# Ordering of the layer-1 multi-scale pooling: Pool/Vector window sums, TensorE pooling matmuls and the modulation-vector transposes around them

A Trainium2 kernel in raw Bass, reviewed for correctness before it was run.

## The reference

~~~python
import jax, jax.numpy as jnp
from jax import lax
import numpy as np
D_MODEL = 1024
BATCH = 1
SEQ = 128
DEPTH = 2
DEC_BATCH = 1
DEC_SEQ = 256
PAST_LEN = 128
GRID_W = 64
N_MIXERS = 2
N_HEADS = 16
N_KV_HEADS = 4
HEAD_DIM = D_MODEL // N_HEADS
Q_PER_KV = N_HEADS // N_KV_HEADS
ROPE_THETA = 10000.0
Q_BLOCK = 128
POOL_WINDOWS = (2, 4, 8, 16)
N_POOL_GROUPS = len(POOL_WINDOWS)
POOL_GROUP_DIM = D_MODEL // N_POOL_GROUPS
N_EXPERT_GROUPS = 4
EXPERTS_PER_GROUP = 8
N_EXPERTS = N_EXPERT_GROUPS * EXPERTS_PER_GROUP
TOP_K_IN_GROUP = 2
D_EXPERT = D_MODEL // 4
N_ATTN_LAYERS = (DEPTH + N_MIXERS - 1) // N_MIXERS
N_POOL_LAYERS = DEPTH // N_MIXERS
N_MOD = 6
EPS = 1e-6
kernel_name = "hybrid_diffusion_gqa_pool_hmoe_step"
F32 = jnp.float32
def rms_norm(x, g):
    xf = x.astype(F32)
    y = xf * lax.rsqrt(jnp.mean(xf * xf, axis=-1, keepdims=True) + EPS)
    return (y * g.astype(F32)).astype(x.dtype)
def ada_modulation(cond, w, b):
    m = jax.nn.silu(cond) @ w + b
    m = m.reshape(cond.shape[0], 1, N_MOD, D_MODEL)
    return tuple(m[:, :, i] for i in range(N_MOD))
def modulate(x, g, shift, scale):
    return rms_norm(x, g) * (1.0 + scale) + shift
def grid_rope_tables(length):
    rows = length // GRID_W
    row = jnp.broadcast_to(jnp.arange(rows, dtype=F32)[:, None], (rows, GRID_W)).reshape(-1)
    col = jnp.broadcast_to(jnp.arange(GRID_W, dtype=F32)[None, :], (rows, GRID_W)).reshape(-1)
    axis_dim = HEAD_DIM // 2
    inv_freq = jnp.power(ROPE_THETA, -jnp.arange(0, axis_dim, 2, dtype=F32) / axis_dim)
    ang = jnp.concatenate([row[:, None] * inv_freq, col[:, None] * inv_freq], axis=-1)
    return jnp.cos(ang), jnp.sin(ang)
def apply_grid_rope(x, cos, sin):
    B, L, n, _ = x.shape
    quarter = HEAD_DIM // 4
    xs = x.astype(F32).reshape(B, L, n, 2, 2, quarter)
    x1 = xs[..., 0, :]
    x2 = xs[..., 1, :]
    c = cos.reshape(1, L, 1, 2, quarter)
    s = sin.reshape(1, L, 1, 2, quarter)
    out = jnp.stack([x1 * c - x2 * s, x2 * c + x1 * s], axis=-2)
    return out.reshape(x.shape).astype(x.dtype)
def qkv_projection(h, w_qkv, q_g, k_g):
    B, L, _ = h.shape
    qkv = h @ w_qkv
    nq = N_HEADS * HEAD_DIM
    nk = N_KV_HEADS * HEAD_DIM
    q = qkv[..., :nq].reshape(B, L, N_HEADS, HEAD_DIM)
    k = qkv[..., nq:nq + nk].reshape(B, L, N_KV_HEADS, HEAD_DIM)
    v = qkv[..., nq + nk:].reshape(B, L, N_KV_HEADS, HEAD_DIM)
    return rms_norm(q, q_g), rms_norm(k, k_g), v
def block_attention(q, k, v):
    B, L, _, _ = q.shape
    nb = L // Q_BLOCK
    qb = q.reshape(B, nb, Q_BLOCK, N_KV_HEADS, Q_PER_KV, HEAD_DIM).transpose(1, 0, 2, 3, 4, 5)
    kf = k.astype(F32)
    vf = v.astype(F32)
    scale = HEAD_DIM ** -0.5
    def one_block(qblk):
        s = jnp.einsum('bqkgd,bskd->bkgqs', qblk.astype(F32), kf) * scale
        p = jax.nn.softmax(s, axis=-1)
        return jnp.einsum('bkgqs,bskd->bqkgd', p, vf).astype(v.dtype)
    o = lax.map(one_block, qb)
    return o.transpose(1, 0, 2, 3, 4, 5).reshape(B, L, N_HEADS * HEAD_DIM)
def attn_mixer_context(h, w_qkv, q_g, k_g, w_o):
    q, k, v = qkv_projection(h, w_qkv, q_g, k_g)
    o = block_attention(q, k, v)
    return o @ w_o, k, v
def attn_mixer_latent(h, k_ctx, v_ctx, w_qkv, q_g, k_g, w_o):
    q, k, v = qkv_projection(h, w_qkv, q_g, k_g)
    cos, sin = grid_rope_tables(h.shape[1])
    q = apply_grid_rope(q, cos, sin)
    k = apply_grid_rope(k, cos, sin)
    k_all = jnp.concatenate([k_ctx.astype(k.dtype), k], axis=1)
    v_all = jnp.concatenate([v_ctx.astype(v.dtype), v], axis=1)
    o = block_attention(q, k_all, v_all)
    return o @ w_o
def multi_scale_pool(h, w_pool, scale):
    B, L, D = h.shape
    hf = h.astype(F32)
    csum = jnp.concatenate([jnp.zeros((B, 1, D), F32), jnp.cumsum(hf, axis=1)], axis=1)
    csum = csum.reshape(B, L + 1, N_POOL_GROUPS, POOL_GROUP_DIM)
    win = jnp.array(POOL_WINDOWS, dtype=jnp.int32)
    left = win // 2
    right = win - left - 1
    t = jnp.arange(L, dtype=jnp.int32)[:, None]
    lo = jnp.maximum(t - left, 0)
    hi = jnp.minimum(t + right + 1, L)
    gi = jnp.arange(N_POOL_GROUPS)[None, :]
    window_sum = csum[:, hi, gi] - csum[:, lo, gi]
    mean = window_sum / (hi - lo).astype(F32)[None, :, :, None]
    diff = mean - hf.reshape(B, L, N_POOL_GROUPS, POOL_GROUP_DIM)
    out = jnp.einsum('blgc,gcd->blgd', diff, w_pool.astype(F32)).reshape(B, L, D)
    return (out * scale.astype(F32)).astype(h.dtype)
def hierarchical_moe(h, w_group, w_expert, w_gate, w_up, w_down):
    B, L, D = h.shape
    x = h.reshape(B * L, D)
    xf = x.astype(F32)
    group_logits = xf @ w_group.astype(F32)
    group_prob = jax.nn.softmax(group_logits, axis=-1)
    g_idx = jnp.argmax(group_logits, axis=-1)
    g_w = jnp.take_along_axis(group_prob, g_idx[:, None], axis=1)[:, 0]
    exp_logits = jnp.einsum('td,gde->tge', xf, w_expert.astype(F32))
    sel = jnp.take_along_axis(exp_logits, g_idx[:, None, None], axis=1)[:, 0]
    top_logit, top_j = lax.top_k(sel, TOP_K_IN_GROUP)
    weights = g_w[:, None] * jax.nn.softmax(top_logit, axis=-1)
    e_idx = g_idx[:, None] * EXPERTS_PER_GROUP + top_j
    combine = jnp.sum(jax.nn.one_hot(e_idx, N_EXPERTS, dtype=F32) * weights[..., None], axis=1)
    a = jnp.einsum('td,edf->tef', x, w_gate)
    b = jnp.einsum('td,edf->tef', x, w_up)
    hid = jax.nn.silu(a) * b * combine[:, :, None].astype(x.dtype)
    y = jnp.einsum('tef,efd->td', hid, w_down)
    return y.reshape(B, L, D)
def setup_inputs(seed: int = 0) -> dict:
    key = jax.random.key(seed)
    ks = jax.random.split(key, 24)
    def nrm(k, shape, s):
        return jax.random.normal(k, shape, F32) * s
    dq = (N_HEADS + 2 * N_KV_HEADS) * HEAD_DIM
    return {
        "x_prompt": nrm(ks[0], (BATCH, SEQ, D_MODEL), 1.0),
        "x_sample": nrm(ks[1], (DEC_BATCH, DEC_SEQ, D_MODEL), 1.0),
        "c": nrm(ks[2], (DEC_BATCH, D_MODEL), 1.0),
        "cache_k": nrm(ks[3], (DEC_BATCH, N_ATTN_LAYERS, PAST_LEN, N_KV_HEADS, HEAD_DIM), 1.0),
        "cache_v": nrm(ks[4], (DEC_BATCH, N_ATTN_LAYERS, PAST_LEN, N_KV_HEADS, HEAD_DIM), 1.0),
        "c_ctx": nrm(ks[5], (D_MODEL,), 1.0),
        "norm_mix_g": 1.0 + nrm(ks[6], (DEPTH, D_MODEL), 0.02),
        "norm_ffn_g": 1.0 + nrm(ks[7], (DEPTH, D_MODEL), 0.02),
        "ada_w": nrm(ks[8], (DEPTH, D_MODEL, N_MOD * D_MODEL), D_MODEL ** -0.5),
        "ada_b": nrm(ks[9], (DEPTH, N_MOD * D_MODEL), 0.02),
        "attn_w_qkv": nrm(ks[10], (N_ATTN_LAYERS, D_MODEL, dq), D_MODEL ** -0.5),
        "attn_q_norm": 1.0 + nrm(ks[11], (N_ATTN_LAYERS, HEAD_DIM), 0.02),
        "attn_k_norm": 1.0 + nrm(ks[12], (N_ATTN_LAYERS, HEAD_DIM), 0.02),
        "attn_w_o": nrm(ks[13], (N_ATTN_LAYERS, N_HEADS * HEAD_DIM, D_MODEL), (N_HEADS * HEAD_DIM) ** -0.5),
        "pool_w": nrm(ks[14], (N_POOL_LAYERS, N_POOL_GROUPS, POOL_GROUP_DIM, POOL_GROUP_DIM), POOL_GROUP_DIM ** -0.5),
        "pool_scale": 1.0 + nrm(ks[15], (N_POOL_LAYERS, D_MODEL), 0.1),
        "moe_w_group": nrm(ks[16], (DEPTH, D_MODEL, N_EXPERT_GROUPS), D_MODEL ** -0.5),
        "moe_w_expert": nrm(ks[17], (DEPTH, N_EXPERT_GROUPS, D_MODEL, EXPERTS_PER_GROUP), D_MODEL ** -0.5),
        "moe_w_gate": nrm(ks[18], (DEPTH, N_EXPERTS, D_MODEL, D_EXPERT), D_MODEL ** -0.5),
        "moe_w_up": nrm(ks[19], (DEPTH, N_EXPERTS, D_MODEL, D_EXPERT), D_MODEL ** -0.5),
        "moe_w_down": nrm(ks[20], (DEPTH, N_EXPERTS, D_EXPERT, D_MODEL), D_EXPERT ** -0.5),
    }
def reference(x_prompt, x_sample, c, cache_k, cache_v, c_ctx, norm_mix_g, norm_ffn_g, ada_w, ada_b,
              attn_w_qkv, attn_q_norm, attn_k_norm, attn_w_o, pool_w, pool_scale,
              moe_w_group, moe_w_expert, moe_w_gate, moe_w_up, moe_w_down):
    x = x_prompt
    cond_ctx = c_ctx[None, :]
    new_k_list = []
    new_v_list = []
    for l in range(DEPTH):
        sh1, sc1, g1, sh2, sc2, g2 = ada_modulation(cond_ctx, ada_w[l], ada_b[l])
        h = modulate(x, norm_mix_g[l], sh1, sc1)
        if l % N_MIXERS == 0:
            a = l // N_MIXERS
            m, k, v = attn_mixer_context(h, attn_w_qkv[a], attn_q_norm[a], attn_k_norm[a], attn_w_o[a])
            new_k_list.append(k)
            new_v_list.append(v)
        else:
            p = l // N_MIXERS
            m = multi_scale_pool(h, pool_w[p], pool_scale[p])
        x = x + g1 * m
        h = modulate(x, norm_ffn_g[l], sh2, sc2)
        x = x + g2 * hierarchical_moe(h, moe_w_group[l], moe_w_expert[l], moe_w_gate[l],
                                      moe_w_up[l], moe_w_down[l])
    y_prompt = x
    new_k = jnp.stack(new_k_list, axis=1)
    new_v = jnp.stack(new_v_list, axis=1)
    x = x_sample
    for l in range(DEPTH):
        sh1, sc1, g1, sh2, sc2, g2 = ada_modulation(c, ada_w[l], ada_b[l])
        h = modulate(x, norm_mix_g[l], sh1, sc1)
        if l % N_MIXERS == 0:
            a = l // N_MIXERS
            m = attn_mixer_latent(h, cache_k[:, a], cache_v[:, a], attn_w_qkv[a], attn_q_norm[a],
                                  attn_k_norm[a], attn_w_o[a])
        else:
            p = l // N_MIXERS
            m = multi_scale_pool(h, pool_w[p], pool_scale[p])
        x = x + g1 * m
        h = modulate(x, norm_ffn_g[l], sh2, sc2)
        x = x + g2 * hierarchical_moe(h, moe_w_group[l], moe_w_expert[l], moe_w_gate[l],
                                      moe_w_up[l], moe_w_down[l])
    y_sample = x
    return (y_prompt, y_sample, new_k, new_v)
_drawn_inputs = setup_inputs
def setup_inputs(seed=0):
    import zlib
    import numpy as np
    out = dict(_drawn_inputs(seed))
    spreads = {}
    factors = {'attn_q_norm': 3.36}
    for name, (base, spread) in spreads.items():
        noise = np.random.default_rng([zlib.crc32(name.encode()), seed]).standard_normal(out[name].shape)
        drawn = base * np.exp(spread * noise) if base else spread * noise
        out[name] = __import__('jax').numpy.asarray(drawn.astype(out[name].dtype))
    for name, factor in factors.items():
        out[name] = (out[name] * factor).astype(out[name].dtype)
    return out
~~~

## The kernel before

This version failed with a data race:

~~~text
RaceCondition: Single-core race (core 0)
WRITE(adaw) without proper synchronization with prior op READ(adaw) which is Pool instruction #162, but this WRITE is only synchronized with Pool instructions through #161.
Prior Instruction I-877 :  PL TensorTensor wait:S[sums2_order]>=4 out=[dt.float32@adaw_set+152:[[8192, 128], [416, 2], [1, 256]]] in=[dt.float32@adaw_set+4311:[[8192, 128], [416, 2], [1, 256]], dt.float32@adaw_set+152:[[8192, 128], [416, 2], [1, 256]]] op=AluOpType.subtract  update:S[diff2_ready]++1
Current Instruction I-880 :  PL TensorTensor wait:S[s_pool]>=32 out=[dt.float32@adaw_set+4160:[[8192, 128], [416, 2], [1, 415]]] in=[dt.float32@adaw_set+832:[[8192, 128], [416, 2], [1, 415]], dt.float32@adaw_set+833:[[8192, 128], [416, 2], [1, 415]]] op=AluOpType.add  update:S[sums2_order]++1
~~~

Parts that the change does not touch are left out, as marked.

~~~python
from contextlib import ExitStack
import numpy as np
import concourse.bass as bass
from concourse import mybir
F32 = mybir.dt.float32
U32 = mybir.dt.uint32
ALU = mybir.AluOpType
ACT = mybir.ActivationFunctionType
AX = mybir.AxisListType
P = 128
D = 1024
KD = D // P
NTOK = 384
TT = NTOK // P
CTX = 128
HEADS, KVH, HD = 16, 4, 64
QKV = (HEADS + 2 * KVH) * HD
NORMED = (HEADS + KVH) * HD
KEYS = 512
NE, NG, EPG = 32, 4, 8
FE = 256
EPS = 1e-6
SCALE = HD ** -0.5
TC = 64
EXTRA = (2 * NTOK - 1) // TC
NT = NE + EXTRA
RING = 4
NBUF = 4
ACH = 512
NCH = 6 * D // ACH
NONE = 4096.0
NMOD = 6 * KD
CONDS = ((0, 0, CTX), (1, CTX, NTOK))
_COLS = {}
# ... lines 35 to 40 left out
NCONST = _n
WINDOWS = (2, 4, 8, 16)
PADW = 8 + CTX + 16 + (NTOK - CTX) + 8
SEGS = ((0, 8, CTX), (CTX, 8 + CTX + 16, NTOK - CTX))
# ... lines 45 to 79 left out
class Chain:
    def __init__(self, eng, sem, n=0):
        self.eng, self.sem, self.n = eng, sem, n
    def __call__(self, ins):
        self.n += 1
        ins.then_inc(self.sem, 1)
        self.eng.wait_ge(self.sem, self.n)
def build(nc, x_prompt, x_sample, c, cache_k, cache_v, c_ctx, norm_mix_g, norm_ffn_g, ada_w, ada_b,
          attn_w_qkv, attn_q_norm, attn_k_norm, attn_w_o, pool_w, pool_scale, moe_w_group, moe_w_expert,
          moe_w_in, moe_w_out, consts, counts, y_prompt, y_sample, new_k, new_v,
          rows_dram, x_dram):
    with ExitStack() as ctx:
        def sb(name, shape, dt=F32):
            return ctx.enter_context(nc.sbuf_tensor(name, shape, dt))
        def sem(name):
            return ctx.enter_context(nc.semaphore(name))
# ... lines 96 to 99 left out
        xtok = sb("xtok", [P, TT, D])
        qkv = sb("qkv", [P, TT, QKV])
        con = sb("con", [P, NCONST])
        rowsA = sb("rowsA", [56, P])
        rowsB = sb("rowsB", [96, P])
        gains = sb("gains", [P, 56])
        bias = sb("bias", [P, 2, NMOD])
        condT = sb("condT", [P, KD, 32])
        adas = sb("adas", [P, 4, ACH])
        mods = sb("mods", [P, 2, NMOD, 2])
        wr = sb("wr", [P, 2, KD, NG + NE])
        qg = sb("qg", [P, 2, HD])
        ss = sb("ss", [P, 64])
        rt = sb("rt", [P, 640])
        wts = sb("wts", [P, 2, TT])
        gidx = sb("gidx", [P, NT], U32)
        sidx = sb("sidx", [P, NT, 2], U32)
        wm = sb("wm", [P, NT, 2])
        wcur = sb("wcur", [P, 2, 2])
        dg = sb("dg", [P, TT, P])
        gcur = sb("gcur", [P, NBUF], U32)
        scur = sb("scur", [P, 2, 2], U32)
        extra_e = sb("extra_e", [1, EXTRA + 1], U32)
        def C(name):
            a, w = _COLS[name]
            return con[:, a:a + w]
        ident, ones, upper = C("ident"), C("ones"), C("upper")
        low = ring[:, 0:2, :].rearrange("p a b -> p (a b)")
        wqkv = [low[:, n * KD * 512:(n + 1) * KD * 512].rearrange("p (k n) -> p k n", k=KD) for n in range(3)]
        qT = low[:, 0:KD * NTOK].rearrange("p (k t) -> p k t", k=KD)
        cache = low[:, KD * NTOK:KD * NTOK + 2 * KVH * HD].rearrange("p (a n) -> p a n", a=2)
        o = KD * 512
        kT = low[:, o:o + KVH * KEYS].rearrange("p (h t) -> p h t", h=KVH)
        o += KVH * KEYS
        probsT = low[:, o:o + 2 * 3 * 512].rearrange("p (a k t) -> p a k t", a=2, k=3)
        o += 2 * 3 * 512
        probs = low[:, o:o + 4 * 2 * NTOK].rearrange("p (u j t) -> p u j t", u=4, j=2)
        high = ring[:, 2:4, :].rearrange("p a b -> p (a b)")
        wo = high[:, 0:KD * D].rearrange("p (k n) -> p k n", k=KD)
        ada_place = [high[:, KD * D:], adaw[:, 0].rearrange("p k n -> p (k n)"), adaw[:, 1].rearrange("p k n -> p (k n)"),
                     high[:, 0:KD * ACH], high[:, KD * ACH:KD * D]]
        TAIL, LEFT, RIGHT, HIGH0, HIGH1 = range(5)
        ADA_AT = [TAIL, LEFT, RIGHT, HIGH0, HIGH1] + [(i + 2) % 3 for i in range(5, 16)]
        ADA_AT += [HIGH0, HIGH1, TAIL, HIGH0, HIGH1, TAIL, RIGHT, RIGHT]
        ADA_USE = [ADA_AT[:i + 1].count(ADA_AT[i]) for i in range(2 * NCH)]
        ADA_PRIOR = [max([j for j in range(i) if ADA_AT[j] == ADA_AT[i]], default=-1) for i in range(2 * NCH)]
        tmp = [xtok[:, :, :].rearrange("p t d -> p (t d)")[:, i * NORMED:(i + 1) * NORMED] for i in range(2)]
        free = qkv[:, :, :].rearrange("p t n -> p (t n)")
        xgT = free[:, 1536:2560].rearrange("p (b n) -> p b n", b=2)
        gated = free[:, 2560:2816].rearrange("p (b n) -> p b n", b=2)
        hid = free[:, 2816:3072].rearrange("p (b n) -> p b n", b=2)
        hidT = free[:, 3072:3328].rearrange("p (b n) -> p b n", b=2)
        glat, gdiff = free[:, 3328:3840], free[:, 3840:4352]
        junk = free[:, 3328:4352]
        sq = free[:, 3200:3200 + 2 * NTOK].rearrange("p (b n) -> p b n", b=2)
        rstd = free[:, 3200 + 2 * NTOK:3200 + 3 * NTOK]
        rcount = free[:, 0:4 * NTOK].rearrange("p (g t) -> p g t", g=4)
        sums = free[:, 4 * NTOK:4 * NTOK + 4 * PADW].rearrange("p (a k t) -> p a k t", a=2, k=2)
        cc = adaw[:, :, :, :].rearrange("p a k n -> p (a k n)")
        xg = cc[:, 0:2048].rearrange("p (b n) -> p b n", b=NBUF)
        yout = cc[:, 2048:3072].rearrange("p (b n) -> p b n", b=2)
        padded = cc[:, 0:KD * PADW].rearrange("p (k t) -> p k t", k=KD)
        poolw = hT[:, :, :].rearrange("p k t -> p (k t)")[:, 0:2 * D].rearrange("p (g k n) -> p g k n", g=4, k=2)
        flat_h = hT[:, :, :].rearrange("p k t -> p (k t)")
        more_gu = cc[:, 4096:8192]
        more_down = [flat_h[:, 2 * D:3 * D], adas[:, 0:2, :].rearrange("p a n -> p (a n)")]
        at_place = flat_h[:, 0:6 * P].rearrange("p (i n) -> p i n", i=6)
        in_tile = flat_h[:, 6 * P:6 * P + 6 * NT].rearrange("p (i n) -> p i n", i=6)
        sums2 = cc[:, KD * PADW:(KD + 4) * PADW].rearrange("p (a k t) -> p a k t", a=2, k=2)
        bank = [ctx.enter_context(nc.psum_tensor(f"bank{i}", [P, 512], F32)) for i in range(3)]
        pairs = [ctx.enter_context(nc.psum_tensor(f"bank{i}", [P, 2, 512], F32)) for i in (3, 5)]
        bank += [pair[:, i, :] for pair in pairs for i in range(2)]
        bank.append(ctx.enter_context(nc.psum_tensor("bank7", [P, 512], F32)))
        s_const, s_rows, s_x, s_wo, s_cache, s_wr, s_qg, s_pool, s_out, s_xout = map(sem, (
            "s_const", "s_rows", "s_x", "s_wo", "s_cache", "s_wr", "s_qg", "s_pool", "s_out", "s_xout"))
        s_wqkv = [sem(f"s_wqkv{n}") for n in range(3)]
        s_adaw = [sem(f"s_adaw{i}") for i in range(5)]
        pool_order, dve_order = sem("pool_order"), sem("dve_order")
        cond_zero, rows_mm, rows_read, cond_ready = map(sem, ("cond_zero", "rows_mm", "rows_read", "cond_ready"))
        ada_mm, ada_copied, ada_vec, mods_ready = map(sem, ("ada_mm", "ada_copied", "ada_vec", "mods_ready"))
        ss_ready, std_x, xn_ready = sem("ss_ready"), sem("std_x"), sem("xn_ready")
        ms_x = sem("ms_x")
        xt_mm, xt_copied, hn_mm, hn_copied, h_ready = map(sem, ("xt_mm", "xt_copied", "hn_mm", "hn_copied", "h_ready"))
        qkv_mm, qkv_copied, qkv_sq, qk_ms, qk_std, qkv_done = map(sem, (
            "qkv_mm", "qkv_copied", "qkv_sq", "qk_ms", "qk_std", "qkv_done"))
        qk_summed = sem("qk_summed")
        qk_mm, qk_copied, k_mm, k_copied = map(sem, ("qk_mm", "qk_copied", "k_mm", "k_copied"))
        sc_mm, sc_max, sc_exp, sc_normed = map(sem, ("sc_mm", "sc_max", "sc_exp", "sc_normed"))
        pt_mm, pt_copied, pt3_mm, pt3_copied, pv_mm, o_copied = map(sem, (
            "pt_mm", "pt_copied", "pt3_mm", "pt3_copied", "pv_mm", "o_copied"))
        side_mm, side_copied = sem("side_mm"), sem("side_copied")
        mix_mm = [sem(f"mix_mm{n}") for n in range(3)]
        x_new = [sem(f"x_new{n}") for n in range(3)]
        sq_ready, st_mm, ms_ready, std_ready, xr_ready, h_new, h_ctx = map(sem, (
            "sq_ready", "st_mm", "ms_ready", "std_ready", "xr_ready", "h_new", "h_ctx"))
        pad_zero, diff_ready, diff2_ready, sums2_order = map(sem, ("pad_zero", "diff_ready", "diff2_ready", "sums2_order"))
        lgT_mm, lgT_copied = sem("lgT_mm"), sem("lgT_copied")
        lg_mm, lg_read, gexp, apart, texp, picked = map(sem, ("lg_mm", "lg_read", "gexp", "apart", "texp", "picked"))
        cnt_mm, over_ready, over_mm, slots_ready = map(sem, ("cnt_mm", "over_ready", "over_mm", "slots_ready"))
        hb_mm, hb_copied, tab_mm, idx_ready, xg_clear = map(sem, (
            "hb_mm", "hb_copied", "tab_mm", "idx_ready", "xg_clear"))
        s_rowst = [sem(f"s_rowst{t}") for t in range(TT)]
        s_win = [sem(f"s_win{b}") for b in range(RING)]
        s_wout = [sem(f"s_wout{b}") for b in range(RING)]
        s_more, s_more_out = sem("s_more"), sem("s_more_out")
        LAST = [NE - RING + (b + 1) % RING for b in range(RING)]
        PER_LAYER = [2 + (LAST[b] - RING - 1 - b) // RING for b in range(RING)]
        s_xg = [sem(f"s_xg{b}") for b in range(NBUF)]
        s_y = [sem(f"s_y{b}") for b in range(2)]
        xs_w, xs_g, xs_y, x_idx, x_products, x_moved, x_silu, x_down, x_y, x_order = (
            [sem(f"{n}{l}") for l in range(2)] for n in (
                "xs_w", "xs_g", "xs_y", "x_idx", "x_products", "x_moved", "x_silu", "x_down", "x_y", "x_order"))
        def pool_group(eng, E, g, sums, order, done):
            eng.wait_ge(h_new if g < 2 else h_ctx, KD + TT)
            eng.wait_ge(s_pool, 32)
            src, n, step = padded[:, 2 * g:2 * g + 2], PADW, 1
            while step < WINDOWS[g]:
                dst = sums[:, step.bit_length() % 2]
                n -= step
                order(E.tensor_tensor(dst[:, :, 0:n], src[:, :, 0:n], src[:, :, step:step + n], ALU.add))
                src, step = dst, 2 * step
            for first, at, m in SEGS:
                a = at - WINDOWS[g] // 2
                total, own = src[:, :, a:a + m], padded[:, 2 * g:2 * g + 2, at:at + m]
                order(E.tensor_tensor(total, total,
                                      rcount[:, g, first:first + m].unsqueeze(1).to_broadcast([P, 2, m]), ALU.mult))
                last = E.tensor_tensor(own, total, own, ALU.subtract)
                if first == 0:
                    order(last)
            last.then_inc(done, 1)
        def extra_tiles(eng, n_extra, body):
            with eng.If(n_extra > 0):
                body(0)
                with eng.If(n_extra > 1):
                    with eng.Fori(1, EXTRA) as j:
                        with eng.If(n_extra > j):
                            body(j)
        def scattered(l, s, p):
            return s * (8 * (l + 1)) + (256 * l - 8 * p * (l + 1))
        def users(l, b, n):
            return l * ((NE - b + n - 1) // n)
        xg_mm, xgT_ready, gu_mm, silu_ready, hid_ready, hid_mm, hidT_ready, down_mm, y_ready = map(sem, (
            "xg_mm", "xgT_ready", "gu_mm", "silu_ready", "hid_ready", "hid_mm", "hidT_ready", "down_mm", "y_ready"))
        s_xin = [sem(f"s_xin{t}") for t in range(TT)]
        std_t, dg_ready, nt_mm = sem("std_t"), sem("dg_ready"), sem("nt_mm")
        results_in, extras_over, gates_mm, y_order = map(sem, ("results_in", "extras_over", "gates_mm", "y_order"))
        x1_mm, x1_copied = sem("x1_mm"), sem("x1_copied")
        AFTER_QKV = {g: 3 + g for g in range(1, 7)}
        LATE = AFTER_QKV[6] + 1
        BETWEEN = LATE + 6
        UNITS = [(t, kv, i) for t in (1, 2, 0) for kv in range(KVH) for i in range(2)]
        NU = len(UNITS)
        STEPS = NU + 4
        SIDE = {7: ("q", 0), 8: ("q", 1), 11: ("k", 0)}
        SIDE.update({4 * n + 6: ("o", n) for n in range(NU // 4)})
        SIDE_STEPS = sorted(SIDE)
        QK_NORM_STEP = 3
        MODS_STEP = 5
        WO_STEPS = {19 + d: d for d in range(KD)}
        WO_BANKS = (2, 7)
        QTILES = (1, 2, 0)
        TURNED = (("q", 1, 0), ("q", 1, 1), ("k", 1, 0), ("k", 0, 0), ("k", 2, 0), ("q", 2, 0), ("q", 2, 1))
        TURNED_BANKS = (3, 4, 5, 6, 5, 3, 4)
        PT_BANK, PT3_BANK = 1, 7
        POOL_ORDER = (0, 1, 4, 5, 2, 3, 6, 7)
        POOL_BANKS = (3, 4, 6, 5, 7, 3, 4, 5)
        TILES_BACK = (1, 2, 0)
        RAW_BANKS = (7, 5)
        def ada_bank(i):
            return bank[i % 2]
        def mod(l, i, k, cond):
            return mods[:, l, i * KD + k, cond:cond + 1]
        block = ctx.enter_context(nc.Block())
        @block.sync
        def _(sp):
            def load_ada(i):
                if ADA_PRIOR[i] >= 0:
                    sp.wait_ge(ada_mm, ADA_PRIOR[i] + 1)
                sp.dma_start(ada_place[ADA_AT[i]], ada_w[i // NCH, i % NCH]).then_inc(s_adaw[ADA_AT[i]], 16)
            def load_in(l, e, b, arrived):
                sp.dma_start(ring[:, b, 0:2 * KD * FE],
                             moe_w_in[l, bass.ds(e, 1)].rearrange("o p n -> (o p) n")).then_inc(arrived, 16)
            def load_out(l, e, b, arrived):
                sp.dma_start(ring[:, b, 2 * KD * FE:],
                             moe_w_out[l, bass.ds(e, 1)].rearrange("o p n -> (o p) n")).then_inc(arrived, 16)
            def load_expert(l, b):
                load_in(l, b, b, s_win[b])
                load_out(l, b, b, s_wout[b])
            sp.dma_start(xtok[:, 1:3, :], x_sample[0].rearrange("(t p) d -> p t d", p=P)).then_inc(s_x, 16)
            sp.dma_start(xtok[:, 0, :], x_prompt[0]).then_inc(s_x, 16)
            sp.dma_start(con[:, :], consts).then_inc(s_const, 16)
            def load_qkv(n):
                sp.dma_start(wqkv[n].rearrange("p k n -> p (k n)"), attn_w_qkv[n]).then_inc(s_wqkv[n], 16)
            for i in range(4):
                load_ada(i)
            load_qkv(0)
            load_qkv(1)
            load_ada(4)
            load_qkv(2)
            for i in range(5, 8):
                load_ada(i)
            sp.wait_ge(ada_mm, 5)
            sp.dma_start(wo.rearrange("p k n -> p (k n)"), attn_w_o).then_inc(s_wo, 16)
            for i in range(8, LATE + 3):
                load_ada(i)
            for l in range(2):
                if l == 0:
                    sp.wait_ge(pv_mm, NU // 4)
                    for b in range(2):
                        load_expert(l, b)
                    sp.wait_ge(mix_mm[0], 2 * KD)
                    load_expert(l, 2)
                    for i in range(LATE + 3, BETWEEN):
                        load_ada(i)
                    sp.wait_ge(ada_mm, LATE + 4)
                    load_expert(l, 3)
                    sp.wait_ge(ada_mm, BETWEEN)
                    sp.wait_ge(ada_vec, BETWEEN)
                    sp.wait_ge(xg_mm, 1)
                else:
                    sp.wait_ge(extras_over, 1)
                    for i in range(BETWEEN, 2 * NCH - 2):
                        load_ada(i)
                    sp.wait_ge(diff2_ready, 2)
                    load_ada(2 * NCH - 2)
                    sp.wait_ge(ada_mm, 2 * NCH - 3)
                    load_expert(l, 2)
                    sp.wait_ge(ada_mm, 2 * NCH - 2)
                    load_expert(l, 3)
                    load_ada(2 * NCH - 1)
                    sp.wait_ge(ada_mm, 2 * NCH)
# ... lines 331 to 376 left out
        def _(pool):
            G = nc.gpsimd
# ... lines 379 to 476 left out
        def _(act):
            A = nc.scalar
# ... lines 479 to 589 left out
            def modulate_act(n, l, scale, shift, place):
                for k in range(KD):
                    act.wait_ge(xr_ready, n // 2 * KD + k + 1)
                    A.activation(place(k), hT[:, k, CTX:NTOK], ACT.Identity, bias=mod(l, shift, k, 1),
                                 scale=mod(l, scale, k, 1)).then_inc(h_new, 1)
            for l in range(2):
                if l:
# ... lines 597 to 604 left out
                    def place_first_half(n):
# ... lines 606 to 610 left out
                        for k in range(4):
                            last = A.activation(padded[:, k, at:at + P], bank[3 + 2 * (n % 2)][:, k * P:(k + 1) * P],
                                                ACT.Identity, bias=mod(1, 0, k, int(t > 0)), scale=mod(1, 1, k, int(t > 0)))
                        last.then_inc(h_new, 1)
                    square(0)
                    square(1)
# ... lines 617 to 689 left out
        def _(dve):
            V = nc.vector
# ... lines 692 to 720 left out
            modulation(0, 0, 2)
            V.memset(ss[:, 15:16], 0.0).then_inc(mods_ready, 1)
            dve.wait_ge(hn_copied, 6)
            for cond, a, b in reversed(CONDS):
# ... lines 725 to 771 left out
            for u in range(STEPS):
# ... lines 773 to 800 left out
                if u == MODS_STEP:
                    dve.wait_ge(ada_vec, LATE)
                    modulation(0, 2, 5)
                    V.memset(ss[:, 16:17], 0.0).then_inc(mods_ready, 1)
                if u in WO_STEPS:
                    d = WO_STEPS[u]
# ... lines 807 to 819 left out
            def norm_dve(n, l, scale, shift, place):
# ... lines 821 to 829 left out
                for k in range(KD):
# ... lines 831 to 833 left out
                    V.tensor_scalar(place(k), hT[:, k, 0:CTX], mod(l, scale, k, 0), mod(l, shift, k, 0),
                                    ALU.mult, ALU.add).then_inc(h_ctx, 1)
            def pick(values, mark, rev, best, n):
                shape = [P, TT, n]
# ... lines 838 to 842 left out
            def router(l):
# ... lines 844 to 932 left out
                else:
                    dve.wait_ge(ada_vec, 2 * NCH)
                    modulation(1, 5, 6)
                V.memset(ss[:, 17:18], 0.0).then_inc(mods_ready, 1)
                dve.wait_ge(tab_mm, l * 2 + 2)
                order(V.tensor_copy(wm[:, :, 0], bank[6][:, 0:NT]))
# ... lines 939 to 1020 left out
            def place_second_half(n):
# ... lines 1022 to 1026 left out
                for k in range(4, KD):
                    last = V.tensor_scalar(padded[:, k, at:at + P], bank[4 + 2 * (n % 2)][:, (k - 4) * P:(k - 3) * P],
                                           mod(1, 1, k, int(t > 0)), mod(1, 0, k, int(t > 0)), ALU.mult, ALU.add)
                last.then_inc(h_ctx, 1)
            scale_tile(0)
            scale_tile(1)
# ... lines 1033 to 1041 left out
            order(V.tensor_tensor(m, m, gains[:, 32:40].unsqueeze(2).to_broadcast([P, KD, 2]), ALU.mult))
            V.memset(ss[:, 18:19], 0.0).then_inc(mods_ready, 1)
            add_pooled()
            norm_dve(2, 1, 4, 3, lambda k: hT[:, k, 0:CTX])
# ... lines 1046 to 1048 left out
        def _(pe):
            T = nc.tensor
# ... lines 1051 to 1054 left out
            def ada(i):
# ... lines 1056 to 1067 left out
                last.then_inc(ada_mm, 1)
            def ada_vectors(i):
                pe.wait_ge(ada_copied, i + 1)
                l, n = i // NCH, i % NCH
# ... lines 1072 to 1094 left out
            for i in range(4):
                ada(i)
                if i:
                    ada_vectors(i - 1)
            ada_vectors(3)
            def turn(n):
                (kind, t, q), b = TURNED[n], TURNED_BANKS[n]
# ... lines 1102 to 1116 left out
            for g in range(9):
# ... lines 1118 to 1129 left out
                if g == 0:
                    pe.wait_ge(mods_ready, 1)
                if g == 8:
                    for n in range(2, len(TURNED)):
# ... lines 1134 to 1136 left out
                if g - 1 in AFTER_QKV:
                    ada_vectors(AFTER_QKV[g - 1])
                if g == 6:
                    turn(0)
# ... lines 1141 to 1154 left out
            for u in range(STEPS):
# ... lines 1156 to 1209 left out
                if u in WO_STEPS:
                    d = WO_STEPS[u]
                    if d == 0:
                        pe.wait_ge(s_wo, 16)
                        pe.wait_ge(mods_ready, 2)
                        pe.wait_ge(o_copied, 4)
                        pe.wait_ge(pt3_copied, 16)
# ... lines 1217 to 1234 left out
            for l in range(2):
# ... lines 1236 to 1240 left out
                else:
                    ada(BETWEEN + 4)
                    ada(BETWEEN + 5)
                    ada_vectors(BETWEEN + 4)
                    ada_vectors(BETWEEN + 5)
                if l == 0:
                    pe.wait_ge(s_wr, 160)
                for k in range(KD):
                    pe.wait_ge(h_new, l * (KD + TT) + k + 1)
                    pe.wait_ge(h_ctx, l * (KD + TT) + k + 1)
                    last = T.matmul(bank[7][0:NG + NE, 0:NTOK], wr[:, l, k, :], hT[:, k, :], start=k == 0, stop=k == KD - 1)
                last.then_inc(lgT_mm, 1)
# ... lines 1253 to 1257 left out
                if l == 0:
                    ada_vectors(LATE)
                    ada(LATE + 2)
                    ada_vectors(LATE + 1)
                else:
                    ada(BETWEEN + 6)
# ... lines 1264 to 1297 left out
                if l == 0:
                    ada(LATE + 3)
                    ada_vectors(LATE + 2)
                else:
                    ada(BETWEEN + 7)
                    ada_vectors(BETWEEN + 6)
                keep(0)
                keep(1)
# ... lines 1306 to 1311 left out
                if l == 0:
                    ada(LATE + 4)
                    ada_vectors(LATE + 3)
                else:
                    ada_vectors(BETWEEN + 7)
                keep(4)
                keep(5)
                if l == 0:
                    ada(LATE + 5)
                    ada_vectors(LATE + 4)
                    ada_vectors(LATE + 5)
                pe.wait_ge(slots_ready, l * 12 + 12)
                for i in range(6):
# ... lines 1325 to 1338 left out
                    rows_T_mm(q).then_inc(xg_mm, 1)
                def rows_T_mm(q):
                    for i in range(4):
                        last = T.transpose(bank[2][:, i * P:(i + 1) * P], xg[:, q, i * P:(i + 1) * P], ident)
                    return last
                def weights_wait(s, b, fifth, fifth_n, arrived, each):
                    if b == RING:
                        pe.wait_ge(fifth, fifth_n)
                    elif isinstance(s, int) and s < RING:
                        pe.wait_ge(arrived[b], each * (l * PER_LAYER[b] + 1))
                    else:
                        pe.wait_ge(arrived[b], s * (each // RING) + (each * (l * PER_LAYER[b] + 2) - (each // RING) * (RING + 1 + b)))
                def gate_up(s, p, b, old=True):
                    pe.wait_ge(xgT_ready, l * NE + s + 1)
                    weights_wait(s, b, s_more, 16 * l + 16, s_win, 16)
                    if old:
                        pe.wait_ge(hid_ready, l * NE + s - 1)
                    gate_up_mm(p, b).then_inc(gu_mm, 1)
                def gate_up_mm(p, b):
                    w = (more_gu if b == RING else ring[:, b, 0:2 * KD * FE]).rearrange("p (g k f) -> p g k f", g=2, k=KD)
                    xk = xgT[:, p].rearrange("p (i a c) -> p i a c", i=4, a=2)
                    for k in range(KD):
                        for a in range(2):
                            last = T.matmul(bank[p][64 * a:64 * a + 64, 0:2 * P], xk[:, k % 4, k // 4],
                                            w[:, :, k, a * P:(a + 1) * P], start=k == 0, stop=k == KD - 1,
                                            skip_group_check=True)
                    return last
                def hidden_T(s, p, old=True):
                    pe.wait_ge(hid_ready, l * NE + s + 1)
                    if old:
                        pe.wait_ge(hidT_ready, l * NE + s)
                    T.transpose(bank[3][:, 0:P], hid[:, p], ident).then_inc(hid_mm, 1)
                def down(s, p, b, old=True):
                    pe.wait_ge(hidT_ready, l * NE + s + 1)
                    weights_wait(s, b, s_more_out, 32 * l + 32, s_wout, 16)
                    if old:
                        pe.wait_ge(y_ready, l * NE + s - 1)
                    down_products(p, b).then_inc(down_mm, 1)
                def down_products(p, b):
                    w = more_down if b == RING else [ring[:, b, (2 * KD + KD // 2 * j) * FE:(2 * KD + KD // 2 * (j + 1)) * FE]
                                                     for j in range(2)]
                    for j in range(2):
                        for a in range(2):
                            last = T.matmul(bank[4 + p][64 * a:64 * a + 64, :], hidT[:, p, 64 * j:64 * j + 64],
                                            w[j][:, a * 512:(a + 1) * 512], start=j == 0, stop=j == 1,
                                            skip_group_check=True)
                    return last
                def place(s, q):
                    if isinstance(s, int) and s <= RING:
                        return s
                    return (q - 1) % RING
                def step(s, q, more=True, old=2):
                    gate_up(s, q % 2, place(s, q), old=old >= 1)
                    if more:
                        rows_T(s + 1, (q + 1) % NBUF)
                    down(s - 1, (q + 1) % 2, place(s - 1, (q - 1) % NBUF), old=old >= 2)
                    hidden_T(s, q % 2)
                pe.wait_ge(mods_ready, 3 + 2 * l)
                rows_T(0, 0, old=False)
                gate_up(0, 0, 0, old=False)
                rows_T(1, 1)
                hidden_T(0, 0, old=False)
                gate_rows()
                pe.wait_ge(x1_copied, l * 6 + 6)
                first = RING + 2
                for s in range(1, first):
                    step(s, s % NBUF, old=s - 1)
                loops = (NE - 1 - first) // RING
                with pe.Fori(0, loops) as r:
                    for q in range(RING):
                        step(r * RING + (first + q), (first + q) % RING)
                for s in range(first + RING * loops, NE):
                    step(s, s % NBUF, more=s + 1 < NE)
                down(NE - 1, (NE - 1) % 2, place(NE - 1, (NE - 1) % NBUF))
                pe.wait_ge(x_down[l], 1)
                n_extra = pe.value_load(extra_e[0:1, EXTRA:EXTRA + 1], min_val=0, max_val=EXTRA)
                pe.wait_ge(y_ready, l * NE + NE)
                def extra(j):
                    pe.wait_ge(xs_g[l], j * 16 + 16)
                    rows_T_mm(0).then_inc(x_products[l], 1)
                    pe.wait_ge(x_moved[l], j * 3 + 1)
                    pe.wait_ge(xs_w[l], j * 32 + 32)
                    gate_up_mm(0, 3).then_inc(x_products[l], 1)
                    pe.wait_ge(x_moved[l], j * 3 + 2)
                    T.transpose(bank[3][:, 0:P], hid[:, 0], ident).then_inc(x_products[l], 1)
                    pe.wait_ge(x_moved[l], j * 3 + 3)
                    down_products(0, 3).then_inc(x_down[l], 1)
                extra_tiles(pe, n_extra, extra)
                if l == 0:
                    T.matmul(bank[3][:, 0:2], ident, C("sel2"), start=True, stop=True).then_inc(extras_over, 1)
                    for n, t in enumerate(TILES_BACK):
                        pe.wait_ge(dg_ready, n + 1)
                        for q in range(2):
                            if n == 2:
                                pe.wait_ge(h_ctx if q else h_new, KD + 1)
                            for k in range(4):
                                last = T.matmul(bank[3 + 2 * (n % 2) + q][:, k * P:(k + 1) * P],
                                                xtok[:, t, (4 * q + k) * P:(4 * q + k + 1) * P], dg[:, t], start=True, stop=True)
                            last.then_inc(nt_mm, 1)
                    for n in range(6):
                        t, q = TILES_BACK[n // 2], n % 2
                        if n == 1:
                            pe.wait_ge(h_new, KD + 2)
                        if n >= 2:
                            pe.wait_ge(xt_copied, 6 + n - 1)
                        for k in range(4):
                            last = T.transpose(bank[RAW_BANKS[n % 2]][:, k * P:(k + 1) * P],
                                               xtok[:, t, (4 * q + k) * P:(4 * q + k + 1) * P], ident)
                        last.then_inc(xt_mm, 1)
                    ada(BETWEEN)
                    ada(BETWEEN + 1)
                    ada_vectors(BETWEEN)
                    ada(BETWEEN + 2)
                    ada_vectors(BETWEEN + 1)
                    pe.wait_ge(xt_copied, 12)
                    pe.wait_ge(s_pool, 32)
                    for i, k in enumerate(POOL_ORDER):
                        g = k // 2
                        if g < 2:
                            pe.wait_ge(diff2_ready, g + 1)
                        else:
                            pe.wait_ge(diff_ready, g - 1)
                        if i == 4:
                            ada_vectors(BETWEEN + 2)
                            ada(BETWEEN + 3)
                        if i >= 5:
                            pe.wait_ge(x_new[2], (2, 4, 8)[i - 5])
                        for first, at, m in SEGS:
                            for j in range(2):
                                last = T.matmul(bank[POOL_BANKS[i]][:, first:first + m],
                                                poolw[:, g, j, (k % 2) * P:(k % 2 + 1) * P],
                                                padded[:, 2 * g + j, at:at + m], start=j == 0, stop=j == 1)
                        last.then_inc(mix_mm[2], 1)
                    ada_vectors(BETWEEN + 3)
_INS = ["x_prompt", "x_sample", "c", "cache_k", "cache_v", "c_ctx", "norm_mix_g", "norm_ffn_g", "ada_w", "ada_b",
        "attn_w_qkv", "attn_q_norm", "attn_k_norm", "attn_w_o", "pool_w", "pool_scale", "moe_w_group",
        "moe_w_expert", "moe_w_in", "moe_w_out"]
_OUTS = [(1, CTX, D), (1, NTOK - CTX, D), (1, 1, CTX, KVH, HD), (1, 1, CTX, KVH, HD)]
def laid_out(inputs):
    v = {n: np.asarray(a) for n, a in inputs.items()}
    w = v["attn_w_o"][0].reshape(2, 2, HEADS // 4, HD, D).transpose(0, 2, 1, 3, 4)
    v["attn_w_o"] = w.reshape(KD, P, D).transpose(1, 0, 2).reshape(P, KD * D)
    depth = v["ada_w"].shape[0]
    v["ada_w"] = v["ada_w"].reshape(depth, KD, P, NCH, ACH).transpose(0, 3, 2, 1, 4).reshape(depth, NCH, P, KD * ACH)
    v["attn_w_qkv"] = v["attn_w_qkv"][0].reshape(KD, P, 3, 512).transpose(2, 1, 0, 3).reshape(3, P, KD * 512)
    gate, up, down = v["moe_w_gate"], v["moe_w_up"], v["moe_w_down"]
    v["moe_w_in"] = np.concatenate([w.reshape(depth, NE, P, KD * FE) for w in (gate, up)], 3)
    v["moe_w_out"] = down.reshape(depth, NE, 2, P, D).transpose(0, 1, 3, 2, 4).reshape(depth, NE, P, 2 * D)
    return v
def kernel(**inputs):
    import concourse.bacc as bacc
    from concourse.bass_utils import run_bass_kernel_spmd
    nc = bacc.Bacc("TRN2", target_bir_lowering=False, num_devices=1)
    placed = laid_out(inputs)
    arrays = {f"in_{n}": np.ascontiguousarray(placed[n]) for n in _INS}
    arrays["in_constants"] = constants()
    arrays["in_counts"] = window_counts()
    args = [nc.dram_tensor(n, a.shape, F32, kind="ExternalInput").ap() for n, a in arrays.items()]
    args += [nc.dram_tensor(f"out_{i}", s, F32, kind="ExternalOutput").ap() for i, s in enumerate(_OUTS)]
    args += [[nc.dram_tensor(f"{n}{l}", (NTOK, D), F32, kind="Internal").ap() for l in range(m)] for n, m in (("rows", 2), ("x", 1))]
    build(nc, *args)
    r = run_bass_kernel_spmd(nc, [arrays], core_ids=[0])
    return tuple(r.results[0][f"out_{i}"] for i in range(len(_OUTS)))
~~~

## The change

The change completes the synchronisation of the layer-1 pooling mixer. The second window group on each engine waits until the first group has finished with the shared partial-sum scratch. TensorE waits until every modulated tile has left PSUM before it reuses those banks for pooling products. The adaLN vectors of chunk `BETWEEN + 2` move behind the pooling loop and behind `mods_ready` 4, so that VectorE has read the earlier vectors before their bank is written again.

~~~diff
--- before.py
+++ after.py
@@ -211,8 +211,10 @@
                 "xs_w", "xs_g", "xs_y", "x_idx", "x_products", "x_moved", "x_silu", "x_down", "x_y", "x_order"))
         def pool_group(eng, E, g, sums, order, done):
             eng.wait_ge(h_new if g < 2 else h_ctx, KD + TT)
             eng.wait_ge(s_pool, 32)
+            if g % 2:
+                eng.wait_ge(done, 1)
             src, n, step = padded[:, 2 * g:2 * g + 2], PADW, 1
             while step < WINDOWS[g]:
                 dst = sums[:, step.bit_length() % 2]
                 n -= step
@@ -1450,17 +1452,18 @@
                     ada_vectors(BETWEEN)
                     ada(BETWEEN + 2)
                     ada_vectors(BETWEEN + 1)
                     pe.wait_ge(xt_copied, 12)
+                    pe.wait_ge(h_new, KD + TT)
+                    pe.wait_ge(h_ctx, KD + TT)
                     pe.wait_ge(s_pool, 32)
                     for i, k in enumerate(POOL_ORDER):
                         g = k // 2
                         if g < 2:
                             pe.wait_ge(diff2_ready, g + 1)
                         else:
                             pe.wait_ge(diff_ready, g - 1)
                         if i == 4:
-                            ada_vectors(BETWEEN + 2)
                             ada(BETWEEN + 3)
                         if i >= 5:
                             pe.wait_ge(x_new[2], (2, 4, 8)[i - 5])
                         for first, at, m in SEGS:
@@ -1468,8 +1471,10 @@
                                 last = T.matmul(bank[POOL_BANKS[i]][:, first:first + m],
                                                 poolw[:, g, j, (k % 2) * P:(k % 2 + 1) * P],
                                                 padded[:, 2 * g + j, at:at + m], start=j == 0, stop=j == 1)
                         last.then_inc(mix_mm[2], 1)
+                    pe.wait_ge(mods_ready, 4)
+                    ada_vectors(BETWEEN + 2)
                     ada_vectors(BETWEEN + 3)
 _INS = ["x_prompt", "x_sample", "c", "cache_k", "cache_v", "c_ctx", "norm_mix_g", "norm_ffn_g", "ada_w", "ada_b",
         "attn_w_qkv", "attn_q_norm", "attn_k_norm", "attn_w_o", "pool_w", "pool_scale", "moe_w_group",
         "moe_w_expert", "moe_w_in", "moe_w_out"]
~~~

## The check

The check is the build for the chip, then a run in the instruction-level simulator with its race detector on. The run must end, and the outputs must be finite and agree with the reference within bounds. The ways it can end:

A. it passes
B. a data race: two accesses to the same memory (SBUF, PSUM or DRAM) that nothing orders, a PSUM bank conflict among them
C. a semaphore race: a wait that different increments can meet, or an increment or clear that is not ordered with a wait and can change what the wait sees
D. deadlock or hang: instructions wait on each other for ever, whether the build finds the cycle, the simulator stops, or the run times out
E. NaN or inf turns up in an output or on the way
F. wrong values: finite, but they differ from the reference by more than the check allows
G. a read of memory that was never written or still holds another tile's data, or an access out of bounds
H. the build refuses the kernel: no space, an operand or instruction that the hardware rules do not allow, or a check of the builder such as low-precision accumulation
I. the chip stops the program with an error

## The review, before the run

**Scratch `sums2` / `sums` (the reported race).** `PADW` is 416, so `sums2[:, 1]` starts at 3328 + 832 = 4160. The last subtract of group 0 reads from 4160 + 151 = 4311. Group 1's first add writes from 4160.
- That subtract carries no `order`; it only increments `done`. Program order on Pool is not enough: the Trainium skill's "GPSIMD Engine Reference" says consecutive Pool instructions are no barrier.
- `if g % 2: eng.wait_ge(done, 1)` waits on exactly that increment.
- On VectorE, group 2 (window 8) ends in `sums[:, 1]` and group 3 starts by writing `sums[:, 1]`. The same line covers it through `diff_ready`.
- Call order must be 0,1 and 2,3. The tool message shows group 0 then 1 on Pool. PE's waits `diff2_ready, g + 1` and `diff_ready, g - 1` assume the same. No self-deadlock.

**PSUM banks 3 to 7.** The placing reads use banks 3 and 5 (`place_first_half`) and 4 and 6 (`place_second_half`). The raw transposes use 7 and 5.
- `POOL_BANKS = (3, 4, 6, 5, 7, 3, 4, 5)`. At i = 1 PE writes bank 4 knowing only `diff2_ready` 1, which implies `h_new` but not `h_ctx`.
- The new `pe.wait_ge(h_ctx, KD + TT)` closes that. `xt_copied` 12 closes 7 and 5.
- Both counts reach 8 + 3 = 11 from three placements per engine. All six `nt_mm` groups are issued earlier, so no cycle appears.
- Reuse at i = 5, 6, 7 (banks 3, 4, 5, first used at i = 0, 1, 3) waits for `x_new[2]` 2, 4, 8. This fits two increments per item.

**Vector bank.** `WO_BANKS` guarded by `mods_ready` 2, and `rows_T` guarded by `mods_ready` 3 + 2l, point to bank 2 for `ada_vectors`.
- The old `ada_vectors(BETWEEN + 2)` at i == 4 could write it while VectorE read chunks 16 and 17. The Trainium skill's "PSUM — Partial Sum Buffer" makes any such overlap in a bank and quadrant a collision.
- `pe.wait_ge(mods_ready, 4)` orders it. The increments are 1, 2, 3 (router 0), 4 (before `add_pooled`), 5 (router 1), so 4 is the right value.

**Deadlock from the move.** This place deserves the least trust.
- PE at i = 5 needs `x_new[2]` 2, hence `add_pooled`, hence the modulation before `mods_ready` 4.
- If that unseen modulation waits for `ada_vec` 19 or more, PE now never reaches `ada_vectors(BETWEEN + 2)`.
- The `gains[:, 32:40]` multiply, apparently by `pool_scale`, indicates that it makes gate 2, chunks 16 and 17, which needs 18. Both of those vectors are still issued before the loop.
- The visible waits (`LATE` = 10 for mods up to 4, `2 * NCH` for the last) use exact counts, so 18 is the likely value.
- Shift and scale 3 and 4 (chunks 18 to 21) must come later. Chunks 20 and 21 already came after this loop in the old code.

**Chunk pipeline.** `ada(BETWEEN + 3)` uses bank 1, whose chunk 17 was copied before `ada_vectors(BETWEEN + 1)` ran. With four `adas` slots, copying chunk 19 should need only vectors through 15. Delaying vector 18 should block nothing.

**SP loads.**
- Chunk 21 waits `ada_mm` 19, reached before the loop.
- Chunk 22 overwrites 4096..8191, which includes `sums2` up to 4992. It follows `diff2_ready` 2.
- Expert loads wait `ada_mm` 21 and 22, matching the last users of HIGH1 and TAIL.

**Indices and values.** Window 16 leaves n = 401, and the largest read end is 152 − 8 + 256 = 400. Padding of 8/16/8 covers left 8 and right 7. The arithmetic is unchanged.

**Semaphores.** From the visible code `diff_ready`, `h_ctx` and `mods_ready` are raised by VectorE, `h_new` by ScalarE and `diff2_ready` by Pool. No wait can be met by a foreign increment there.

**Residual risk.** Layer 1 after the pooling has not been shown to run in this arrangement. A further unordered access in the unseen `add_pooled`, statistics or second-layer code is the main alternative.

A 0.53, B 0.25, C 0.03, D 0.09, E 0.01, F 0.05, G 0.02, H 0.01, I 0.01

Forecast: A

## The result

The version passed the check. It also gave the right result on a Trainium2 chip.

## Why

**Pool scratch.** The earlier run decides this one.
- It stopped on group 1's first add, which writes from 4160. Group 0's last subtract still reads from 4311.
- Both lie in `sums2[:, 1]`: `KD * PADW` is 3328, and one `a` step is 2 · 416 = 832, so it starts at 4160.
- That subtract takes `order` only when `first == 0`. For the second segment its only increment is `last.then_inc(done, 1)`.
- The new lines `if g % 2:` and `eng.wait_ge(done, 1)` wait on exactly that increment. Group 0 has no such wait, and its subtract comes before group 1's wait in code order, so the wait can be met.
- Waiting on `order`'s semaphore alone would not have helped, because the last subtract never raises it.

**VectorE scratch.** Group 2 has window 8 and uses steps 1, 2 and 4, so it ends in `sums[:, 1]`. Group 3 starts by writing `sums[:, 1]`. The same line orders them through `diff_ready`. A version that guarded only the Pool groups is not run.

**Bank 4.**
- `place_second_half` reads it for n = 0 and n = 2 and then raises `h_ctx`.
- The pooling loop writes bank 4 at i = 1, where k = 1 and g = 0. The loop's own wait there is `diff2_ready` 1, and group 0 itself waits on `h_new`, not `h_ctx`.
- `pe.wait_ge(h_ctx, KD + TT)` asks for 8 + 3 = 11, which covers the third placement.
- A count one lower would leave the n = 2 read of bank 4 uncovered by this wait.
- Whether `xt_copied` 12 already implied this is not settled by the printed lines, and the old order was never reported as a race here.

**The moved vectors.**
- `BETWEEN` is 16, so the vectors of chunk 18 now follow the loop and `pe.wait_ge(mods_ready, 4)`; its matmuls, `ada(BETWEEN + 2)`, stay before the loop.
- The increments of `mods_ready` come at `ss[:, 15:16]`, `16:17`, the router of layer 0, `18:19` and the router of layer 1. Four therefore means the one just before `add_pooled()`.
- A wait for 5 could not be met: PE reaches this line before layer 1's logit matmuls, and the fifth increment comes from layer 1's router, after those.
- A wait for 3 would already be met in layer 0, before `rows_T`, and would order nothing new.

**No cycle from the move.** In code order VectorE raises `mods_ready` to 4 and then calls `add_pooled()`. PE issues `ada_vectors(BETWEEN)` and `ada_vectors(BETWEEN + 1)` before the loop, waits for `x_new[2]` at i = 5 to 7, and only then reaches the vectors of chunk 18. The body of `add_pooled()` is not printed; its name and place indicate that it raises `x_new[2]`. If so, a VectorE modulation that waited for chunk 18's vectors would have left PE at i = 5 and VectorE waiting on each other. The run ended, so on that reading it does not wait for them.

**SP loads.** Chunk 21 shares TAIL with chunk 18 and needs `ada_mm` 19. `ada(BETWEEN + 2)` raises that before the loop. Chunk 22 goes to RIGHT, words 4096 to 8191, which overlaps `sums2` up to 4992. `sp.wait_ge(diff2_ready, 2)` holds it until both Pool groups are done.

**Not settled.** The change holds three repairs, and only the Pool race was seen to fail. No run leaves out the `h_new` and `h_ctx` waits, or the move of `ada_vectors(BETWEEN + 2)`, so their need is read from the code. The bank that `ada_vectors` writes is inferred.

## On a chip

The race detector judges declared ordering, while the Trainium skill's page "PSUM — Partial Sum Buffer" says that colliding accesses to one bank and quadrant can give wrong data on the chip, even near the overlap without the error being raised. This version also gave the right result on a Trainium2 chip; nothing shown says how much timing margin there was.

## The review in hindsight

The forecast of A was right. The deciding step was matching the reported addresses to `sums2[:, 1]` and seeing that the last subtract "only increments `done`", which is what the new wait names. The deadlock check was also the right one to work hardest: it placed `ada_vectors(BETWEEN + 2)` after the `x_new[2]` waits and argued that the modulation before `mods_ready` 4 needs only 18 vectors. The finished run bears that out.

One argument is weaker than it looks. The review supports the Pool race with the skill's statement that consecutive Pool instructions are no barrier. That page's hazard is a read of partitions that a different core wrote. Here both instructions work on the same partitions, lane for lane, so the ground for the repair is the detector's report, not that page.

The 0.25 left on B was for lines not printed.

## What to carry to other kernels

When a scratch buffer passes from one group of instructions to the next on the same engine, check that the next first writer comes behind a wait that covers the last reader, or behind an explicit drain; the earlier run here was stopped for exactly that gap. When a producer step is moved behind a loop, list every wait inside the loop and make sure that none of them depends on the moved step. For PSUM banks used again, follow each bank to its last reader and check the wait's count against that reader's increment.
